# A change to a kernel

A Trainium2 kernel in raw Bass. Each change is traced through the code before it is run; then its result is given, and at the end why.

## The inputs

From the reference program:

~~~python
D_MODEL = 1024
BATCH = 1
SEQ = 256
DEPTH = 2
CTX_LEN = 256
GRID_W = 64
HEAD_DIM = 64
N_Q_HEADS = 4
N_KV_HEADS = 2
Q_PER_KV = N_Q_HEADS // N_KV_HEADS
Q_W = N_Q_HEADS * HEAD_DIM
KV_W = N_KV_HEADS * HEAD_DIM
FOURIER_GROUPS = 4
FOURIER_GROUP_W = 64
F_W = FOURIER_GROUPS * FOURIER_GROUP_W
N_BRANCH = 4
BRANCH_W = 256
IN_W = 3 * (Q_W + 2 * KV_W) + F_W + N_BRANCH * D_MODEL
Q_BLOCK = 128
WINDOW = 128
NA_KH_MAX = 8
NA_KW = 16
ROPE_THETA = 10000.0
N_EXPERTS = 16
EXPERT_FF = 1024
EC_CAPACITY = 2
N_MOD = 6
DN_ALPHA = (2 * DEPTH) ** 0.25
DN_BETA = (8 * DEPTH) ** -0.25
LN_EPS = 1e-6
RMS_EPS = 1e-6
NEG_INF = -1e30
DEEPNORM_ALPHA = (2 * DEPTH) ** 0.25
DEEPNORM_BETA = (8 * DEPTH) ** -0.25
LN_EPS_2 = 1e-5
CONV_CH = D_MODEL
CONV_WIDTH = 31
SSM_INNER = D_MODEL
SSM_HEAD_DIM = 64
SSM_HEADS = SSM_INNER // SSM_HEAD_DIM
SSM_GROUPS = 2
SSM_HPG = SSM_HEADS // SSM_GROUPS
SSM_STATE = 128
SSM_CONV = 4
SSM_CHUNK = 128
EVEN_MIX = CONV_CH + SSM_INNER
GLA_HEADS = 4
def setup_inputs(seed=0):
    out = dict(first_inputs(seed))
    for name, value in second_inputs(seed + 1).items():
        if name != "x":
            out[name + "_2"] = value
    return out
def setup_inputs(seed=0):
    import zlib
    import numpy as np
    out = dict(_drawn_inputs(seed))
    spreads = {}
    factors = {'ctx': 8.0,
     'c_ctx': 3.891,
     'b_mod': 8.0,
     'qk_gain': 8.0,
     'sink_logit': 64.0,
     'na_rpb': 8.0,
     'even_conv_b_2': 8.0,
     'even_conv_ln_g_2': 8.0,
     'even_conv_ln_b_2': 8.0,
     'even_ssm_conv_b_2': 8.0,
     'even_d_skip_2': 8.0,
     'even_ssm_norm_g_2': 8.0,
     'odd_b_gate_2': 5.736,
     'odd_head_norm_g_2': 25.251}
    for name, (base, spread) in spreads.items():
        noise = np.random.default_rng([zlib.crc32(name.encode()), seed]).standard_normal(out[name].shape)
        drawn = base * np.exp(spread * noise) if base else spread * noise
        out[name] = __import__('jax').numpy.asarray(drawn.astype(out[name].dtype))
    for name, factor in factors.items():
        out[name] = (out[name] * factor).astype(out[name].dtype)
    return out
~~~

## The kernel

This version passes the check below. Parts that the changes do not touch are left out, as marked.

~~~python
from contextlib import ExitStack
import numpy as np
import concourse.bass as bass
from concourse import mybir
F32 = mybir.dt.float32
U32 = mybir.dt.uint32
ALU = mybir.AluOpType
ACT = mybir.ActivationFunctionType
AX = mybir.AxisListType
P = 128
D = 1024
KT = D // P
S = 256
TB = S // P
UNIT = 2048
UC = UNIT // KT
RING = 8
DEPTH = 2
HD = 64
E = 16
CAP = 32
NEG = -1e30
ALPHA = float((2 * DEPTH) ** 0.25)
# ... lines 24 to 27 left out
GLA_CHUNK, GLA_TAU = 64, 16.0
# ... lines 29 to 35 left out
PARKED = sum(len(held) for _, held in PARKS)
# ... lines 37 to 39 left out
    at, out = 0, {}
# ... lines 41 to 44 left out
VEC, NVEC = columns([
    ("c", 2 * KT), ("b_mod", DEPTH * 48), ("ln1_g", DEPTH * KT), ("ln1_b", DEPTH * KT),
    ("ln2_g", DEPTH * KT), ("ln2_b", DEPTH * KT), ("ln_g", DEPTH * 3 * KT), ("ln_b", DEPTH * 3 * KT),
    ("conv_b", KT), ("conv_ln_g", KT), ("conv_ln_b", KT), ("ssm_conv_b", 12), ("ssm_norm_g", KT),
    ("b_gate", 4), ("head_norm_g", 2), ("conv_w", KT * CONV_W), ("ssm_conv_w", 12 * SSM_W),
    ("qk_gain", DEPTH * 2), ("sink", DEPTH * 4), ("d_skip", KT), ("dt_bias", 1), ("a_log", 1),
    ("w_router", DEPTH * KT * E), ("w_dt", KT * SSM_HEADS), ("w_low", KT * 32), ("w_gate2", 512)])
CON, NCON = columns([
    ("ident", P), ("eps", 2), ("mean", P), ("near", 64), ("iota", CAP), ("chunked", P), ("carry", S),
    ("causal", P), ("headmean", P), ("cos", S), ("sin", S), ("dft", 2 * P), ("seqhalf", 2 * S), ("spare", 2 * S),
    ("window", TB * S)])
FIRST = CON["causal"][0]
LATE_CON, LATE_VEC = CON["chunked"][0], VEC["w_low"][0]
# ... lines 58 to 67 stand in the diff
def constants():
    out = np.zeros((P, NCON), np.float32)
    def put(name, value):
        at, width = CON[name]
        out[:, at:at + width] = np.asarray(value, np.float64).reshape(P, width)
    p = np.arange(P)
    put("ident", np.eye(P))
    put("eps", np.broadcast_to([EPS1, EPS2], (P, 2)))
    put("mean", np.full((P, P), 1.0 / D))
# ... lines 77 to 102 left out
def units_of(w):
    k, n = w.shape
    return w.reshape(k // D, KT, P, n // UC, UC).transpose(3, 0, 2, 1, 4).reshape(-1, P, UNIT)
def weight_stream(i):
    parts, parked = [units_of(i["w_mod"][0][:, :2 * D])[[0, 4, 1, 5, 2, 6, 3, 7]]], []
    for l in range(DEPTH):
# ... lines 109 to 126 left out
    for l in range(DEPTH):
# ... lines 128 to 130 left out
        early = [xa[l]["k"][1:2]] if l else [xa[l]["v"][:1]]
# ... lines 132 to 144 left out
        at, width = VEC[name]
# ... lines 146 to 174 left out
def units_to_parks():
    before, out = 0, []
# ... lines 177 to 180 left out
class Count:
    def __init__(self, engine):
        self.engine, self.n, self.turn, self.per = engine, {}, None, {}
    def at(self, sem, more=1, less=0):
# ... lines 185 to 187 left out
        per = self.per.get(sem.name, 0)
        return value if self.turn is None or not per else self.turn * per + value
    def skip(self, sem, more):
        self.n[sem.name] = self.n.get(sem.name, 0) + more
# ... lines 192 to 195 left out
        self.count, self.times, self.per = count, times, {s.name: k for s, k in per}
# ... lines 197 to 211 left out
def build(nc, ap, out):
    units = ap["units"]
    n_units = units.shape[0] - PARKED
    with ExitStack() as ctx:
        def sb(name, *shape):
            return ctx.enter_context(nc.sbuf_tensor(name, [P, *shape], F32))
        def sem(name):
            return ctx.enter_context(nc.semaphore(name))
# ... lines 220 to 224 left out
        mod = sb("mod", DEPTH * 48, 2)
        small = sb("small", 1216)
        arena = sb("arena", 21504)
        cond = sb("cond", KT * 32)
        slots = sb("slots", MOD_SLOTS, D)
        extra = sb("extra", UC)
        ps = ctx.enter_context(nc.psum_tensor("ps", [P, 8, 512], F32))
# ... lines 232 to 239 left out
        def part(at, *shape, of=arena, rows=P):
            n = int(np.prod(shape))
            v = of[0:rows, at:at + n]
            if len(shape) == 2:
                v = v.rearrange("p (a b) -> p a b", b=shape[1])
            if len(shape) == 3:
                v = v.rearrange("p (a b c) -> p a b c", b=shape[1], c=shape[2])
            if len(shape) == 4:
                v = v.rearrange("p (a b c d) -> p a b c d", b=shape[1], c=shape[2], d=shape[3])
            return v
        def two(x):
            return x if len(x.shape) == 4 else x.rearrange("p (a b) n -> p a b n", b=2)
        ident, mean = C("ident"), C("mean")
        eps1, eps2 = C("eps")[:, 0:1], C("eps")[:, 1:2]
# ... lines 254 to 270 stand in the diff
        wide_token_sums = [part(1024 * (i % 2), 4, S, of=ring[:, 4 + i // 2, :]) for i in range(4)]
        wide_weight_sums = [[part(4 * P * i, 4, P, of=ring[:, 7 - q, :]) for i in range(4)] for q in range(2)]
        gate_blocks = gate.rearrange("p j n -> p (j n)")
        first_product_kept = small[:, 512:512 + S]
# ... lines 275 to 281 left out
        early_mem = slots[:, 0:2, :].rearrange("p a (k s) -> p (a k) s", s=S)
        staged = [part(at, TB, UC) for at in (18432, 13312, 13824)]
        y4_of = [[part(2 * D * q, 2, D, of=uflat(u)) for q in range(2)], [part(D * q, 1, D, of=uflat(u)) for q in range(2)]]
        htok = part(14336, 4, D)
# ... lines 286 to 290 left out
        wpick_of = [part(0, 4, 512, of=uflat(u)), part(5376, TB, 512)]
        spread_early = [part(LATE_VEC, 3, UC, of=vec), part(LATE_CON, 1, UC, of=con), part(0, 1, UC, of=extra),
                        part(20992, 2, UC), part(0, 1, UC, of=cond)]
        spread_rows = [part(2 * D, 4, UC, of=slots[:, :, :].rearrange("p a k -> p (a k)")),
                       part(CON["window"][0], 2, UC, of=con), part(512, 2, UC, of=small)]
        spread_late = [part(7936, 5, UC), part(CON["headmean"][0] + UNIT, 1, UC, of=con), part(512, 2, UC, of=small)]
        parked = [[part(2048, KT, UC)], [part(2048, KT, UC, of=uflat(u))], spread_rows,
                  [part(9216, KT, UC)], [part(11264, KT, UC)], [part(FIRST, KT, UC, of=con)], spread_early,
                  [part(2048, KT, UC)], [part(11264, KT, UC)], [part(16384, KT, UC)],
                  [part(2048, KT, UC, of=uflat(u))], [part(CON["headmean"][0], KT, UC, of=con)], [part(9216, KT, UC)],
                  spread_late, [h[:, :, S:]], spread_early]
        first_parked = 7
        parks_early = sum(len(pieces) for pieces in parked[:first_parked])
        parks_both = sum(len(pieces) for pieces in parked)
        rows_of = lambda pieces: [x[:, k, :] for x in pieces for k in range(x.shape[1])]
        places = iter(parked)
        parked_of = {at: {n: rows_of(next(places)) for n in held} for at, held in PARKS}
# ... lines 308 to 316 left out
        late = [[part(19456, 2, UC), part(19968, 2, UC)], [part(13312, 2, UC)]]
# ... lines 318 to 369 left out
        beta = small[0:64, 1192:1193]
        turned_logits = part(20352, S, rows=64)
        tick = small[:, 1160:1192]
        es, nsink = small[:, 1140:1148], small[:, 1148:1156]
        mx, sums, rec = small[:, 1024:1032], small[:, 1032:1040], small[:, 1040:1048]
# ... lines 375 to 379 left out
        bias_loaded = sem("bias_loaded")
# ... lines 381 to 392 left out
        u_ready = sem("modulated_ready")
# ... lines 394 to 408 left out
        branch_summed = sem("branch_summed")
        merged_step = sem("merged_step")
# ... lines 411 to 418 stand in the diff
        dve_to_pe = sem("operands_ready")
        dve_to_act = sem("arguments_ready")
# ... lines 421 to 453 left out
        tokens_summed = sem("token_blocks_summed")
        first_kept = sem("first_products_kept")
# ... lines 456 to 462 stand in the diff
        mixed_kept = sem("mixed_kept")
        hidden_ready = sem("hidden_ready")
# ... lines 465 to 474 left out
        def _(sp):
            early = VEC["ln1_g"][0]
            sp.dma_start(vec[:, 0:early], ap["vectors"][:, 0:early]).then_inc(vectors_loaded, 16)
# ... lines 478 to 488 left out
            sp.dma_start(vec[:, early:LATE_VEC], ap["vectors"][:, early:LATE_VEC]).then_inc(inputs_loaded, 16)
# ... lines 490 to 508 left out
            def rounds(lo, hi, more):
                with sp.Fori(0, (hi - lo) // RING) as i:
                    for s in range(RING):
                        fetch((lo + s) % RING, i * RING + lo + s - RING + 1 + more,
                              units[bass.ds(i * RING + lo + s, 1)].rearrange("a p n -> (a p) n"))
            for i, (lo, hi) in enumerate(zip(gaps, gaps[1:])):
                more = sum(len(held) for _, held in PARKS[:i])
# ... lines 516 to 519 left out
            norms = 5 * DEPTH + 1
# ... lines 521 to 524 left out
                sp.dma_start(out[:, lo:hi, :], h[:, lo:hi, 0:S]).then_inc(stored, 16)
            sp.wait_ge(stored, 32)
        @block.gpsimd
# ... lines 528 to 546 stand in the diff
                    pool.wait_ge(mixed, 24)
                pool.dma_start(early_mem, ap["memory"]).then_inc(memory_loaded, 16)
                def park(*places):
                    for j in places:
# ... lines 551 to 571 left out
                    pool.dma_start(ap["early_values"][l, c], staged[c]).then_inc(values_stored[c], 16)
                if l == 0:
# ... lines 574 to 586 stand in the diff
            pool.wait_ge(keys_stored, 16 * sum(hosted))
            for c in range(3):
                pool.wait_ge(values_stored[c], 16 * DEPTH)
            for l in range(DEPTH):
# ... lines 591 to 597 left out
        def _(pe):
# ... lines 599 to 613 left out
            def loop(times, body, per):
                assert body % RING == 0
                state["body"] = body
                return count.loop(times, per)
            def after_loop(times, body, products=0):
                state["unit"] += (times - 1) * body
                state["product"] += (times - 1) * products
# ... lines 621 to 671 left out
            def sums(x, n, c, g, ready, value):
# ... lines 673 to 734 left out
            def first_product(w, g, tiles):
                for kt in tiles:
                    pe.wait_ge(u_ready, at(u_ready))
# ... lines 738 to 768 left out
            def modulated(kt):
                pe.wait_ge(u_ready, at(u_ready))
# ... lines 771 to 817 left out
            def mix_branches(l, T):
                nb = T // P
                pairs = [(k, b, t) for k in range(3) for b in range(nb) for t in range(2)]
                products = state["product"]
                base = 2 * (products % 4)
                gb, wb, sb_, tb, vb = base, (base + 2) % 8, (base + 4) % 8, (base + 6) % 8, (base + 7) % 8
                before = 24 * l
                batches_before = 12 * l
                def scores(i):
                    k, b, t = pairs[i]
# ... lines 828 to 830 left out
                    else:
                        pe.wait_ge(exps_ready, before + i)
# ... lines 833 to 839 left out
                def turn(i, j):
                    k, b, t = pairs[i]
# ... lines 842 to 853 stand in the diff
                    n = i // 2
                    first = 0 if b < TB else TB
                    if t == 0 and n:
                        pe.wait_ge(mixed_kept, batches_before + n)
                    pe.wait_ge(turned_kept, 2 * (before + i) + 2)
                    for kb in range(first, 4):
                        for j in range(2):
                            last = nc.tensor.matmul(ps[j * HD:(j + 1) * HD, vb, n % 2 * S + t * P:n % 2 * S + (t + 1) * P],
                                                    val[:, kb, k * P + t * HD:k * P + (t + 1) * HD],
                                                    probT[i % 2][:, j, kb * P:(kb + 1) * P],
                                                    start=(kb == first), stop=(kb == 3))
                    last.then_inc(mixed, 1)
                def attend(i):
                    if i < len(pairs):
                        turn(i, 0)
                    if 0 < i <= len(pairs):
                        mix(i - 1)
                    if i < len(pairs):
                        turn(i, 1)
                    if i + 1 < len(pairs):
# ... lines 874 to 947 left out
            def layer(l):
# ... lines 949 to 1041 left out
                slots = CAP * nb // TB
# ... lines 1043 to 1046 left out
                beside = P // slots
                pairs = 4 // beside
# ... lines 1049 to 1055 left out
                def two_groups(turn):
                    def row_of(w, kt):
                        return w[kt] if isinstance(w, list) else w[:, kt, :]
                    def chunks(bank, lo, lhsT, kept, first):
# ... lines 1060 to 1065 left out
                        last.then_inc(units_used, beside)
# ... lines 1067 to 1080 left out
                    for half in range(TWO_GROUPS):
                        for e4 in range(GROUP):
# ... lines 1083 to 1104 left out
                            pe.wait_ge(act_to_pe, at(act_to_pe, pairs))
# ... lines 1106 to 1252 left out
            def even_mixer():
# ... lines 1254 to 1259 left out
                for c in range(4):
                    project(h, S)
                    if c == 0:
                        pe.wait_ge(keys_staged, sum(hosted))
# ... lines 1264 to 1312 left out
                pe.wait_ge(memory_loaded, 16 * (DEPTH + 1))
# ... lines 1314 to 1454 left out
        def _(act):
            count = Count(act)
            at = count.at
            def link(instruction):
                instruction.then_inc(act_step, 1)
                act.wait_ge(act_step, at(act_step))
# ... lines 1461 to 1471 left out
            def normalize(x, sq, n, tiles, gain, shift, eps, table=None):
# ... lines 1473 to 1479 left out
                A(rstd[:, 0:n], rstd[:, 0:n], ACT.Exp, scale=-0.5).then_inc(inverses_ready, 1)
                if table:
                    nc.scalar.preload_act_table_set(table)
                for kt in range(NORM_ACT):
                    if kt % 2 == 0:
                        act.wait_ge(scaled, at(scaled))
                    A(tiles[:, kt, 0:n], x[:, kt, 0:n], ACT.Identity, bias=shift[:, kt:kt + 1],
                      scale=gain[:, kt:kt + 1]).then_inc(normed, 1)
                count.skip(scaled, (KT - NORM_ACT) // 2)
                state["product"] += 1
            def shifted_normalize(x, sq, n, tiles, gain, shift, eps):
# ... lines 1491 to 1499 left out
                A(rstd[:, 0:n], rstd[:, 0:n], ACT.Exp, scale=-0.5).then_inc(inverses_ready, 1)
                for kt in range(NORM_ACT):
                    if kt % 2 == 0:
                        act.wait_ge(scaled, at(scaled))
                    A(tiles[:, kt, 0:n], x[:, kt, 0:n], ACT.Identity, bias=shift[:, kt:kt + 1],
                      scale=gain[:, kt:kt + 1]).then_inc(normed, 1)
# ... lines 1506 to 1510 left out
            A(cs[:, :, 0:2], V("c").rearrange("p (k s) -> p k s", s=2), ACT.Tanh, scale=0.5).then_inc(act_to_dve, 1)
            def load_quarter(q):
                act.dma_start(quarter[q % 2].rearrange("p k n -> p (k n)"), ap["quarters"][q]).then_inc(quarter_loaded[q % 2], 16)
            def load_bias(l):
                for hd in range(4):
                    for b in range(TB):
                        for r in range(2):
                            first = 3 - 2 * b - r
                            act.dma_start(bias[64 * r:64 * (r + 1), hd * TB + b, :].rearrange("p (r c) -> p r c", c=64),
                                          ap["neighbours"][l, hd, first:first + 4].rearrange("r p c -> p r c"))\
                                .then_inc(bias_loaded, 16)
                load_quarter(16 * l)
                load_quarter(16 * l + 1)
            act.wait_ge(conditions_loaded, 16)
            A(slots[:, 0:2, :], conditions[0], ACT.Tanh, scale=0.5).then_inc(conditions_turned, 1)
# ... lines 1526 to 1530 left out
            def mix_branches(l, T):
                pairs = [(k, b, t) for k in range(3) for b in range(T // P) for t in range(2)]
                base = 2 * (state["product"] % 4)
                gb, sb_, tb = base, (base + 4) % 8, (base + 6) % 8
                before = 24 * l
                def exps(i):
                    if i >= len(pairs):
                        return
                    k, b, t = pairs[i]
# ... lines 1540 to 1542 left out
                    for j in range(2):
                        last = A(prob[i % 2][:, j, lo:512], ps[:, sb_ + j, lo:512], ACT.Exp, scale=HD ** -0.5,
                                 bias=mx[:, q + j:q + j + 1], accum_out=sums[:, q + j:q + j + 1])
# ... lines 1546 to 1551 stand in the diff
                    lo = 0 if pairs[i][1] < TB else S
                    if i >= 2:
                        act.wait_ge(mixed, before + i - 1)
                    for j in range(2):
                        act.wait_ge(turned, 2 * (before + i) + j + 1)
                        A(probT[i % 2][:, j, lo:512], ps[:, tb, lo:512], ACT.Copy).then_inc(turned_kept, 1)
                def next_quarter(chunk):
# ... lines 1559 to 1562 left out
                    if q == 15:
                        act.wait_ge(mixed, 24)
                        act.dma_start(again, ap["tokens"]).then_inc(tokens_again, 16)
                if l == 0:
                    act.wait_ge(rotated, 2)
                    A(conditions[1], conditions[0], ACT.Copy).then_inc(conditions_moved, 1)
                for chunk in range(16):
# ... lines 1570 to 1580 stand in the diff
                        A(gate[:, :, 0:T], gate[:, :, 0:T], ACT.Tanh, scale=0.5).then_inc(gate_kept, 2)
# ... lines 1582 to 1587 stand in the diff
                            else:
                                act.wait_ge(units_used, at(units_used))
                            A(gate[:, j, 0:T], ps[:, gb + j, 0:T], ACT.Tanh, scale=0.5).then_inc(gate_kept, 1)
# ... lines 1591 to 1596 stand in the diff
                        A(gate[:, :, 0:T], ps[:, gb:gb + 2, 0:T], ACT.Tanh, scale=0.5).then_inc(gate_kept, 2)
# ... lines 1598 to 1603 stand in the diff
                        copies(chunk)
                        act.wait_ge(merged_step, done)
                        act.wait_ge(blocks_ready, at(blocks_ready))
                        A(gate[:, :, 0:T], blocks[0][:, 0:4, :].rearrange("p (a b) n -> p a (b n)", b=2), ACT.Tanh,
                          scale=0.5).then_inc(gate_kept, 2)
            def layer(l):
# ... lines 1610 to 1627 left out
                for kind in range(2):
# ... lines 1629 to 1631 left out
                    for q in range(4):
                        last = A(rtmp[32 * q:32 * (q + 1), :, :], qk[32 * (q ^ 1):32 * (q ^ 1) + 32, 4 * kind:4 * kind + 4, 0:S],
                                 ACT.Copy)
# ... lines 1635 to 1640 left out
                def stage(c):
                    act.wait_ge(units_used, at(units_used))
                    A(staged[c], ps[:, 3 if c == 1 else 7, :].rearrange("p (b n) -> p b n", n=UC), ACT.Copy)\
# ... lines 1644 to 1658 left out
                for q in range(4):
                    count.skip(gathered, 1)
                    if q % 2:
                        act.wait_ge(gathered, at(gathered, 0))
                        for j, (kt, st) in enumerate(outputs[2 * ns * q:2 * ns * (q + 1)]):
                            last = A(xs[0][:, kt, :, st * CAP:(st + 1) * CAP],
                                     ps[:, q, j * P:(j + 1) * P].rearrange("p (e n) -> p e n", n=CAP), ACT.Identity,
                                     scale=mod[:, l * 48 + 32 + kt, st:st + 1], bias=mod[:, l * 48 + 24 + kt, st:st + 1])
# ... lines 1667 to 1669 left out
                slots = CAP * nb // TB
                beside = P // slots
                pairs = 4 // beside
                def two_groups():
                    for e8 in range(TWO_GROUPS * GROUP):
# ... lines 1675 to 1678 left out
                        A(xcur[:, :, 0:slots], xs[e8 // GROUP][:, :, e4, 0:slots], ACT.Copy).then_inc(xcur_ready, 1)
                        for p in range(pairs):
                            act.wait_ge(units_used, at(units_used, beside))
# ... lines 1682 to 1710 left out
            def memory_attention(l):
# ... lines 1712 to 1720 left out
                def keep_turned(c):
                    act.wait_ge(pe_to_act, at(pe_to_act))
                    A(xpT[c], ps[:, turn_ + c % 2, :].rearrange("p (a n) -> p a n", n=S), ACT.Copy).then_inc(act_to_pe, 1)
# ... lines 1724 to 1731 left out
            def even_mixer():
# ... lines 1733 to 1735 left out
                A(dtc, dts, ACT.Exp, scale=-1.0).then_inc(act_to_dve, 1)
# ... lines 1737 to 1740 left out
                def gates(use, g):
                    if use >= 2:
                        act.wait_ge(sig_taken, use - 1)
                    A(sig[use % 2], ps[:, g:g + 2, 0:S], ACT.Tanh, scale=0.5).then_inc(act_to_dve, 1)
# ... lines 1745 to 1751 left out
                for c in range(6):
# ... lines 1753 to 1756 left out
                    A(xpad[:, 2 * c:2 * c + 2, SSM_W - 1:], ps[:, g:g + 2, 0:S], ACT.Copy).then_inc(products_taken, 1)
# ... lines 1758 to 1771 left out
                def exponents(p):
# ... lines 1773 to 1781 left out
                    A(decay[p % 2], decay[p % 2], ACT.Exp, scale=-1.0).then_inc(decay_ready, 1)
                exponents(0)
                for p in range(KT):
# ... lines 1785 to 1790 left out
                    A(xk[:, p, :], ps[:, (key_bank + p % 2) % 8, 0:S], ACT.Copy).then_inc(keys_kept, 1)
# ... lines 1792 to 1797 left out
                for c in range(KT // 2):
                    if 2 * c < NORM_ACT:
                        act.wait_ge(normed, NORM_ACT * 2 * DEPTH + 2 * c + 2)
                    else:
                        act.wait_ge(tail_normed, (KT - NORM_ACT) * (2 * DEPTH + 1))
                    A(conv[:, 2 * c:2 * c + 2, :], mixin[:, 2 * c:2 * c + 2, :], ACT.Tanh).then_inc(act_to_dve, 1)
                count.skip(units_used, 4)
            def odd_mixer():
# ... lines 1806 to 1813 left out
                A(gend, eb.rearrange("p h (c n) -> p h c n", n=GLA_CHUNK)[:, :, :, GLA_CHUNK - 1], ACT.Exp,
                  scale=1.0 / GLA_TAU).then_inc(act_to_dve, 1)
# ... lines 1816 to 1818 left out
                def gates(c):
# ... lines 1820 to 1824 left out
                    A(gmid[:, c % 2 * 2:c % 2 * 2 + 2, :], blocks[c % 2][:, 0:4, :].rearrange("p (a b) n -> p a (b n)", b=2),
                      ACT.Tanh, scale=0.5).then_inc(act_to_dve, 1)
# ... lines 1827 to 1839 left out
            for l in range(DEPTH):
# ... lines 1841 to 1846 left out
                for c in range(1, 16):
                    r = relu2[:, 2 * c:2 * c + 2, :].rearrange("p a n -> p (a n)")
                    act.wait_ge(units_used, at(units_used))
                    A(blocks[c % 2][:, 7, :], ps[:, 2 * ((state["product"] + c) % 4), 0:P], ACT.Copy).then_inc(first_kept, 1)
# ... lines 1851 to 1857 left out
        def _(dve):
            count = Count(dve)
            at = count.at
            def link(instruction):
                instruction.then_inc(dve_step, 1)
                dve.wait_ge(dve_step, at(dve_step))
# ... lines 1864 to 1872 left out
            def wide(x, shape, axis=1):
                return x.unsqueeze(axis).broadcast_to(shape)
            def normalize(x, n, tiles, gain, shift):
                g = product(0)
                dve.wait_ge(pe_to_dve, at(pe_to_dve))
                for kt in range(0, KT, 2):
                    pair = x[:, kt:kt + 2, 0:n]
                    v.tensor_tensor(pair, pair, wide(ps[:, g, 0:n], [P, 2, n]), ALU.subtract).then_inc(centred, 1)
                count.skip(squares_ready, KT // 2)
                dve.wait_ge(inverses_ready, at(inverses_ready))
                for kt in range(0, KT, 2):
                    pair = x[:, kt:kt + 2, 0:n]
                    v.tensor_tensor(pair, pair, wide(rstd[:, 0:n], [P, 2, n]), ALU.mult).then_inc(scaled, 1)
# ... lines 1886 to 1891 left out
            def shifted_normalize(x, sq, n, folded, rest, residual, less_shift, tiles, gain, shift):
# ... lines 1893 to 1902 left out
                for c in range(2):
                    v.tensor_tensor(pair[c], pair[c], wide(off, [P, 2, n]), ALU.subtract).then_inc(centred, 1)
# ... lines 1905 to 1919 left out
                def scale(c):
                    v.tensor_tensor(pair[c], pair[c], wide(off, [P, 2, n]), ALU.mult).then_inc(scaled, 1)
# ... lines 1922 to 1978 left out
            def modulate(l, chunk, streams):
                for kt in range(KT):
# ... lines 1981 to 1986 left out
                    last.then_inc(u_ready, 1)
# ... lines 1988 to 1998 left out
            def modulation(s):
# ... lines 2000 to 2005 left out
                link(v.tensor_tensor(to, sums_[:, 0, :, :, 0:2], wide(b_mod, [P, 2, 2, 2], 3), ALU.add))
                link(v.tensor_tensor(to, to, sums_[:, 1, :, :, 0:2], ALU.add))
                dve.wait_ge(tokens_loaded[s], 16)
                for kt in (2 * s, 2 * s + 1):
# ... lines 2010 to 2012 left out
                    last.then_inc(u_ready, 1)
# ... lines 2014 to 2025 left out
            for l in range(DEPTH):
                for chunk in (0, 1, 2, 4, 5):
                    b = V("b_mod")[:, l * 48 + chunk * KT:l * 48 + (chunk + 1) * KT]
                    if chunk in (1, 4) and l * 48 + chunk * KT >= 16:
                        v.tensor_scalar(b, b, 1.0, None, ALU.add)
                    if chunk in (2, 5):
# ... lines 2032 to 2042 stand in the diff
                        if merges > 4:
                            dve.wait_ge(merged_step, merges)
# ... lines 2045 to 2051 stand in the diff
            def conditions_through():
                dve.wait_ge(conditions_turned, 1)
                link(v.scalar_tensor_tensor(conditions[0], slots[:, 0:2, :], 1.0, conditions[0], ALU.add, ALU.mult))
# ... lines 2055 to 2064 left out
            def rotate(l, kind):
                x = qk[:, 4 * kind:4 * kind + 4, 0:S]
                dve.wait_ge(halves_swapped, 2 * l + kind + 1)
                v.tensor_tensor(rtmp, rtmp, wide(C("sin"), [P, 4, S]), ALU.mult)
                link(v.tensor_tensor(x, x, wide(C("cos"), [P, 4, S]), ALU.mult))
# ... lines 2070 to 2078 stand in the diff
                taken(v.tensor_copy(qk[:, 0:2, 0:T], ps[:, g:g + 2, 0:T]))
                if l == 0:
                    conditions_through()
                beside(0)
                keys_and_values(0)
                mark().then_inc(dve_to_act, 1)
                beside(1)
# ... lines 2086 to 2090 left out
                beside(2)
# ... lines 2092 to 2105 left out
                beside(3)
                keys_and_values(1)
                mark().then_inc(dve_to_act, 1)
                beside(4)
# ... lines 2110 to 2114 left out
                beside(5)
                g = product()
                taken(v.tensor_copy(qk[:, 8:10, 0:T], ps[:, g:g + 2, 0:T]))
                beside(6)
                rotate(l, 0)
                dve.wait_ge(bias_loaded, 16 * 16 * (l + 1))
                rows = bias.rearrange("p a (r c) -> p (a r) c", c=64)
                v.scalar_tensor_tensor(rows, rows, HD ** 0.5, wide(C("near"), [P, 32, 64]), ALU.mult, ALU.add)
                beside(7)
                keys_and_values(2)
                beside(8)
                g = product(0)
                dve.wait_ge(pe_to_dve, at(pe_to_dve))
                whole = branch[:, 2:4, 0:T].rearrange("p t (s n) -> p t s n", n=S)
                sums_ = ps[:, g:g + 2, 0:T].rearrange("p t (s n) -> p t s n", n=S)
                link(v.tensor_copy(whole[:, :, :, 0:HALF], sums_[:, :, :, 0:HALF]))
                link(v.tensor_tensor(whole[:, :, :, S - 1:HALF - 1:-1], whole[:, :, :, 1:HALF - 1], sums_[:, :, :, HALF:S], ALU.subtract))
                taken(v.tensor_tensor(whole[:, :, :, 1:HALF - 1], whole[:, :, :, 1:HALF - 1], sums_[:, :, :, HALF:S], ALU.add))
# ... lines 2133 to 2138 stand in the diff
                base = 2 * (state["product"] % 4)
                gb, wb, sb_, vb = base, (base + 2) % 8, (base + 4) % 8, (base + 7) % 8
                before = 24 * l
                if l == 0:
                    modulated_tiles["from"], modulated_tiles["unread"] = conditions[1], unread[1]
                def softmax(i, beside=None):
                    if i >= len(pairs):
                        if beside:
                            beside()
                        return
                    k, b, t = pairs[i]
# ... lines 2150 to 2153 left out
                    if k and b < TB:
                        seen = ps[:, sb_:sb_ + 2, 0:S]
                        mask = (wide(C("window")[:, b * S:(b + 1) * S], [P, 2, S]) if k == 1
# ... lines 2157 to 2165 left out
                    if beside:
                        beside()
# ... lines 2168 to 2176 stand in the diff
                    k, b, t = pairs[i]
                    n = i // 2
                    dve.wait_ge(mixed, before + i + 1)
                    o = 0 if k == 0 else 2 * k + 2
                    v.tensor_copy(branch[:, o:o + 2, b * P:(b + 1) * P],
                                  ps[:, vb, n % 2 * S:(n % 2 + 1) * S].rearrange("p (t n) -> p t n", n=P))\
                        .then_inc(mixed_kept, 1)
                def merge(chunk):
# ... lines 2185 to 2191 left out
                    else:
                        dve.wait_ge(merged_step, 16 * l + chunk)
                        if l == 0:
                            dve.wait_ge(unread_written, min(modulated_tiles["n"], MOD_BOTH))
# ... lines 2196 to 2228 left out
                for chunk in range(16):
# ... lines 2230 to 2252 left out
                    if l == 0:
                        if chunk == 0:
                            dve.wait_ge(conditions_moved, 1)
                        if 2 * chunk == len(pairs):
                            keep(2 * chunk - 1)
                        modulation_tiles(MOD_MIX[chunk] // 2, chunk)
                        if 2 * chunk < len(pairs):
# ... lines 2260 to 2268 left out
                        modulation_tiles(MOD_MIX[chunk] - MOD_MIX[chunk] // 2, chunk)
                    else:
                        keep(chunk - 1)
# ... lines 2272 to 2278 stand in the diff
                xs, wsel, acc, y4, wpick = xs_of[l], wsel_of[l], acc_of[l], y4_of[l], wpick_of[l]
                if l:
                    modulate(l, 0, 2)
                    dve.wait_ge(u_ready, KT * (l + 1))
                    link(v.tensor_scalar(h[:, :, 0:S], h[:, :, 0:S], ALPHA, None, ALU.mult))
                if l:
                    for c in range(3):
                        dve.wait_ge(values_stored[c], 16 * l)
# ... lines 2287 to 2292 stand in the diff
                                    .rearrange("p (k e) -> p k e", e=E),
                                    mod[:, l * 48 + 32:l * 48 + 40, st:st + 1].broadcast_to([P, KT, E]), ALU.mult)
# ... lines 2295 to 2327 left out
                v.tensor_tensor(lg, lp, wide(peak, [P, TB, ns, E], 3), ALU.subtract).then_inc(dve_to_act, 1)
                dve.wait_ge(act_to_dve, at(act_to_dve))
                link(v.tensor_reduce(sums[:, 0:nb], logit[:, 0:nb, :], AX.X, ALU.add))
                link(v.reciprocal(rec[:, 0:nb], sums[:, 0:nb]))
                v.tensor_tensor(aff[:, :, 0:ns, :], lg, wide(rec[:, 0:nb].rearrange("p (b s) -> p b s", s=ns),
# ... lines 2333 to 2360 left out
                slots = CAP * ns
# ... lines 2362 to 2391 left out
                beside = P // slots
                pairs = 4 // beside
# ... lines 2394 to 2401 left out
                def two_groups():
                    for e8 in range(TWO_GROUPS * GROUP):
# ... lines 2404 to 2408 left out
                        for p in range(pairs):
                            dve.wait_ge(units_used, at(units_used, beside + (4 if p == 0 else 0)))
# ... lines 2411 to 2459 left out
            def memory_attention(l):
# ... lines 2461 to 2478 left out
                def softmax(c):
# ... lines 2480 to 2486 left out
                    v.tensor_tensor(xp[c], xp[c], wide(rec[:, two], [P, TB, S], 2), ALU.mult).then_inc(dve_to_pe, 1)
# ... lines 2488 to 2544 left out
            def even_mixer():
# ... lines 2546 to 2651 left out
                for c in range(3):
                    dve.wait_ge(values_stored[c], 16 * DEPTH)
                dve.wait_ge(keys_stored, 16 * sum(hosted))
# ... lines 2655 to 2817 left out
def kernel(**inputs):
# ... lines 2819 to 2837 left out
    ap["late_conditions"] = nc.dram_tensor("late_conditions", (1, D), F32, kind="Internal").ap()
# ... lines 2839 to 2842 left out
~~~

## The check

Each version is built for the chip and then run in the instruction-level simulator with its race detector on. The run must end, and the outputs must be finite and agree with the reference within bounds. A version can fail by a data race, a semaphore race, a deadlock, NaN or inf, wrong values, a read of memory that it has not written, or a refusal by the build. The simulator fills memory that was never written with NaN and refuses most reads of bytes that still belong to an earlier tile.

## Change 1, to the kernel above

~~~diff
--- before.py
+++ after.py
@@ -58,10 +58,22 @@
 HALF = S // 2 + 1
 MOD_SLOTS = 3
 MOD_BOTH = 48
+MOD_EARLY = 70
 MOD_TILES = 80
+AGAIN_SLOTS = 7
+MOD_LATE = 51
+def tile_places(early, late):
+    used, last, places = {}, {}, []
+    for j in range(MOD_EARLY):
+        s = j % early if j < MOD_LATE else (j - MOD_LATE) % (early + late)
+        used[s] = used.get(s, 0) + 1
+        places.append((s, used[s], last.get(s, -1)))
+        last[s] = j
+    return places
+TILE_PLACES = tile_places(MOD_SLOTS, 6)
 MOD_PREPARE = (2, 3, 4, 2, 2, 2, 2, 0, 0)
-MOD_MIX = 12 * (1,) + 4 * (3,)
-MOD_AGAIN = (3, 4, 4, 4, 4, 4, 4, 4, 1)
+MOD_MIX = (1,) + 11 * (2,) + (3, 3, 4, 6)
+MOD_AGAIN = (0, 0, 0, 0, 0, 0, 0, 3, 4, 3)
 GATES, NARROW = 15, 35
 def slot_of(n):
     return n % (RING // 2) if GATES < n < NARROW else n % RING
@@ -254,17 +266,22 @@
         cs = cond[:, :].rearrange("p (k s) -> p k s", s=32)
         mrow = [part(20992, UC), part(20992 + UC, UC)]
         conditions = [part(18944, 2, D), part(FIRST, 2, D, of=con)]
-        late_conditions = part(13824, 1, D)
+        late_slots = [part(at, D) for at in (4096, 5120, 12800, 13824, 14848, 15872)]
+        tile_slots = [slots[:, s, :] for s in range(MOD_SLOTS)] + late_slots
         unread = [h[:, 6:8, :].rearrange("p k n -> p (k n)"), part(7680, D)]
         qk = part(0, 12, 512)
         val = part(6144, 4, 384)
         four = part(7680, 2, 512)
+        scaled_ident = part(0, 2, P, of=small)
         prob = [part(8704, 2, 512), part(9728, 2, 512)]
         gate = part(10752, 2, 512)
         quarter = [part(11776, 2, UC), part(12288, 2, UC)]
         probT = [part(12800, 2, 512), part(13824, 2, 512)]
         bias = part(14848, 8, S)
         branch = part(16896, 8, 512)
+        late_conditions = part(13824, 4, S)
+        again_slots = ([slots[:, s, :].rearrange("p (a n) -> p a n", n=S) for s in range(MOD_SLOTS)] +
+                       [h[:, 0:4, S:], h[:, 4:8, S:], branch[:, 0:4, S:], branch[:, 4:8, S:]])
         fmid = [part(12800, 2, 2 * S), part(13824, 2, 2 * S)]
         nsq = part(8704, 4, 512)
         rtmp = part(10752, 4, S)
@@ -411,8 +428,9 @@
         conditions_loaded = sem("conditions_loaded")
         conditions_stored = sem("conditions_stored")
         conditions_turned = sem("conditions_through_tanh")
+        again_loaded = [sem(f"late_modulation_tile_loaded_{s}") for s in range(AGAIN_SLOTS)]
         conditions_ready = sem("conditions_ready")
-        mod_loaded = [sem(f"modulation_tile_loaded_{s}") for s in range(MOD_SLOTS)]
+        mod_loaded = [sem(f"modulation_tile_loaded_{s}") for s in range(MOD_SLOTS + len(late_slots))]
         conditions_moved = sem("conditions_moved")
         mod_taken = sem("modulation_tiles_taken")
         unread_written = sem("unread_products_written")
@@ -456,7 +474,8 @@
         blocks_ready = sem("product_blocks_ready")
         scores_ready = sem("scores_ready")
         exps_ready = sem("exps_ready")
-        probs_ready = sem("probs_ready")
+        sums_inverted = sem("sums_inverted")
+        scales_ready = sem("diagonal_scales_ready")
         turned = sem("probs_turned")
         turned_kept = sem("turned_kept")
         mixed = sem("values_mixed")
@@ -528,19 +547,40 @@
         def _(pool):
             def modulation_tiles(lo, hi):
                 for j in range(lo, hi):
-                    if j >= MOD_SLOTS:
-                        pool.wait_ge(mod_taken, j - MOD_SLOTS + 1)
-                    pool.dma_start(slots[:, j % MOD_SLOTS, :], ap["turned_mod"][j]).then_inc(mod_loaded[j % MOD_SLOTS], 16)
+                    s, times, before = TILE_PLACES[j]
+                    if before >= 0:
+                        pool.wait_ge(mod_taken, before + 1)
+                    pool.dma_start(tile_slots[s], ap["turned_mod"][j]).then_inc(mod_loaded[s], 16)
             pool.wait_ge(inputs_loaded, 16)
             pool.dma_start(conditions[0].rearrange("p s k -> p (s k)"), bass.AP(ap["conditions"].tensor, 0, [[0, P], [1, 2 * D]]))\
                 .then_inc(conditions_loaded, 16)
             pool.wait_ge(conditions_ready, 1)
             pool.dma_start(ap["late_conditions"], conditions[0][0:1, 0, :]).then_inc(conditions_stored, 16)
-            modulation_tiles(0, MOD_BOTH)
             pool.wait_ge(conditions_stored, 16)
+            used = sum(MOD_PREPARE)
+            issued = used + MOD_SLOTS
+            modulation_tiles(0, issued)
+            for chunk in range(15):
+                used += MOD_MIX[chunk]
+                upto = min(used + (MOD_SLOTS if used < MOD_LATE else len(tile_slots)), MOD_EARLY)
+                if issued <= MOD_LATE + MOD_SLOTS < upto:
+                    pool.wait_ge(mixed, 24)
+                modulation_tiles(issued, upto)
+                issued = upto
+            modulation_tiles(issued, MOD_EARLY)
+            def again_tiles():
+                pool.wait_ge(u_ready, 2 * KT)
+                pool.wait_ge(bias_loaded, 16 * 16 * DEPTH)
+                pool.dma_start(late_conditions.rearrange("p a n -> p (a n)"), bass.AP(ap["late_conditions"].tensor, 0, [[0, P], [1, D]]))\
+                    .then_inc(conditions_loaded, 16)
+                for n in range(MOD_TILES - MOD_EARLY):
+                    if n >= AGAIN_SLOTS:
+                        pool.wait_ge(mod_taken, MOD_EARLY + n - AGAIN_SLOTS + 1)
+                    pool.dma_start(again_slots[n % AGAIN_SLOTS], ap["turned_mod"][MOD_EARLY + n].rearrange("p (a n) -> p a n", n=S))\
+                        .then_inc(again_loaded[n % AGAIN_SLOTS], 16)
             for l in range(DEPTH):
                 if l == 0:
-                    pool.wait_ge(mod_taken, MOD_BOTH)
+                    pool.wait_ge(mod_taken, MOD_EARLY)
                 if l:
                     pool.wait_ge(gate_kept, 32 * DEPTH)
                 else:
@@ -574,13 +614,11 @@
                     pool.wait_ge(normed, 2 * NORM_ACT)
                     pool.dma_start(con[:, FIRST:], ap["constants"][:, FIRST:]).then_inc(constants_again, 16)
                     park(15)
-                    pool.dma_start(late_conditions[:, 0, :], bass.AP(ap["late_conditions"].tensor, 0, [[0, P], [1, D]]))\
-                        .then_inc(conditions_loaded, 16)
                 for c in range(hosted[l]):
                     pool.wait_ge(keys_staged, 2 * l + c + 1)
                     pool.dma_start(ap["late_units"][2 * l + c], late[l][c]).then_inc(keys_stored, 16)
                 if l == 0:
-                    modulation_tiles(MOD_BOTH, MOD_TILES)
+                    again_tiles()
             pool.dma_start(h[:, :, S:], ap["memory"]).then_inc(memory_loaded, 16)
             pool.dma_start(con[:, LATE_CON:FIRST], ap["constants"][:, LATE_CON:FIRST]).then_inc(late_parts_loaded, 16)
             pool.dma_start(vec[:, LATE_VEC:], ap["vectors"][:, LATE_VEC:]).then_inc(late_parts_loaded, 16)
@@ -842,12 +880,12 @@
                     if i == 0 and j == 0:
                         pe.wait_ge(products_taken, products)
                     if j == 0:
-                        pe.wait_ge(probs_ready, before + i + 1)
+                        pe.wait_ge(scales_ready, before + i + 1)
                     if i or j:
                         pe.wait_ge(turned_kept, 2 * (before + i) + j)
                     for kb in range(0 if b < TB else TB, 4):
-                        last = nc.tensor.transpose(ps[:, tb, kb * P:(kb + 1) * P],
-                                                   prob[i % 2][:, j, kb * P:(kb + 1) * P], ident)
+                        last = nc.tensor.matmul(ps[:, tb, kb * P:(kb + 1) * P], prob[i % 2][:, j, kb * P:(kb + 1) * P],
+                                                scaled_ident[:, j, :], start=True, stop=True)
                     last.then_inc(turned, 1)
                 def mix(i):
                     k, b, t = pairs[i]
@@ -1546,6 +1584,14 @@
                     if k == 1:
                         last = A(es[:, q:q + 2], es[:, q:q + 2], ACT.Exp)
                     last.then_inc(exps_ready, 1)
+                def scales(i):
+                    if i >= len(pairs):
+                        return
+                    q = i % 2 * 2
+                    act.wait_ge(sums_inverted, before + i + 1)
+                    for j in range(2):
+                        last = A(scaled_ident[:, j, :], ident, ACT.Copy, scale=rec[:, q + j:q + j + 1])
+                    last.then_inc(scales_ready, 1)
                 def copies(i):
                     if i >= len(pairs):
                         return
@@ -1570,11 +1616,13 @@
                     done = 16 * l + chunk
                     if l == 0 and chunk:
                         exps(2 * chunk)
+                        scales(2 * chunk)
                         act.wait_ge(wide_first_ready, chunk)
                         A(first_product_kept, ps[:, gb + 1, 0:S], ACT.Copy).then_inc(wide_first_kept, 1)
                         next_quarter(chunk)
                         copies(2 * chunk)
                         exps(2 * chunk + 1)
+                        scales(2 * chunk + 1)
                         copies(2 * chunk + 1)
                         count.skip(units_used, 1)
                         act.wait_ge(gates_added, chunk)
@@ -1582,6 +1630,7 @@
                     elif l == 0:
                         for j in range(2):
                             exps(j)
+                            scales(j)
                             if j == 0:
                                 act.wait_ge(gates_summed, 1)
                                 next_quarter(chunk)
@@ -1591,6 +1640,7 @@
                             copies(j)
                     elif chunk == 0:
                         exps(chunk)
+                        scales(chunk)
                         act.wait_ge(units_used, at(units_used))
                         act.wait_ge(merged_step, done)
                         next_quarter(chunk)
@@ -1598,6 +1648,7 @@
                         copies(chunk)
                     else:
                         exps(chunk)
+                        scales(chunk)
                         act.wait_ge(units_used, at(units_used))
                         A(blocks[0][:, 7, :], ps[:, gb, 0:P], ACT.Copy).then_inc(first_kept, 1)
                         next_quarter(chunk)
@@ -2032,11 +2083,18 @@
                         v.tensor_scalar(b, b, 0.5, None, ALU.mult)
             modulated_tiles = {"n": 0, "from": conditions[0], "unread": unread[0]}
             def modulation_tiles(n, merges=0):
-                for j in range(modulated_tiles["n"], min(modulated_tiles["n"] + n, MOD_TILES)):
+                for j in range(modulated_tiles["n"], modulated_tiles["n"] + n):
                     to = 16 + j
                     scale = 0.25 if to % 48 // KT in (2, 5) else 0.5
-                    dve.wait_ge(mod_loaded[j % MOD_SLOTS], 16 * (j // MOD_SLOTS + 1))
-                    tile = slots[:, j % MOD_SLOTS, :]
+                    if j < MOD_EARLY:
+                        s, times, before = TILE_PLACES[j]
+                        dve.wait_ge(mod_loaded[s], 16 * times)
+                        tile, by = tile_slots[s], modulated_tiles["from"][:, 0, :]
+                    else:
+                        n, s = j - MOD_EARLY, (j - MOD_EARLY) % AGAIN_SLOTS
+                        dve.wait_ge(again_loaded[s], 16 * (n // AGAIN_SLOTS + 1))
+                        dve.wait_ge(conditions_loaded, 32)
+                        tile, by = again_slots[s], late_conditions
                     if j < MOD_BOTH:
                         if j:
                             dve.wait_ge(unread_written, j)
@@ -2045,7 +2103,7 @@
                         v.tensor_tensor_reduce(modulated_tiles["unread"], tile, modulated_tiles["from"][:, 1, :], scale,
                                                V("b_mod")[:, to:to + 1], ALU.mult, ALU.add, mod[:, to, 1:2])\
                             .then_inc(unread_written, 1)
-                    v.tensor_tensor_reduce(tile, tile, modulated_tiles["from"][:, 0, :], scale,
+                    v.tensor_tensor_reduce(tile, tile, by, scale,
                                            V("b_mod")[:, to:to + 1], ALU.mult, ALU.add, mod[:, to, 0:1])\
                         .then_inc(mod_taken, 1)
                 modulated_tiles["n"] += n
@@ -2070,9 +2128,6 @@
                 v.tensor_tensor(x, x, rtmp, ALU.add).then_inc(rotated, 1)
             def prepare(l, T):
                 ns = T // S
-                if l:
-                    dve.wait_ge(conditions_loaded, 32)
-                    modulated_tiles["from"] = late_conditions
                 def beside(place):
                     modulation_tiles((MOD_AGAIN if l else MOD_PREPARE)[place])
                 g = product()
@@ -2133,6 +2188,8 @@
                 state["product"] += 2
                 taken(mark(), 2)
                 rotate(l, 1)
+                if l:
+                    beside(9)
             def mix_branches(l, T):
                 nb = T // P
                 pairs = [(k, b, t) for k in range(3) for b in range(nb) for t in range(2)]
@@ -2168,9 +2225,7 @@
                     dve.wait_ge(exps_ready, at(exps_ready))
                     if k == 1:
                         link(v.tensor_tensor(sums[:, q:q + 2], sums[:, q:q + 2], es[:, q:q + 2], ALU.add))
-                    link(v.reciprocal(rec[:, q:q + 2], sums[:, q:q + 2]))
-                    pr = prob[i % 2][:, :, lo:512]
-                    v.tensor_tensor(pr, pr, wide(rec[:, q:q + 2], [P, 2, 512 - lo], 2), ALU.mult).then_inc(probs_ready, 1)
+                    v.reciprocal(rec[:, q:q + 2], sums[:, q:q + 2]).then_inc(sums_inverted, 1)
                 def keep(i):
                     if i < 0 or i >= len(pairs) or i % 2 == 0:
                         return
@@ -2272,7 +2327,7 @@
                     count.skip(units_used, 1)
                 merge(15)
                 if l == 0:
-                    modulation_tiles(MOD_BOTH - sum(MOD_PREPARE) - sum(MOD_MIX), 16)
+                    modulation_tiles(MOD_EARLY - sum(MOD_PREPARE) - sum(MOD_MIX), 16)
             def layer(l):
                 T = 512 if l == 0 else S
                 nb, ns = T // P, T // S
@@ -2287,6 +2342,7 @@
                 prepare(l, T)
                 if l:
                     dve.wait_ge(keys_stored, 16 * hosted[0])
+                    dve.wait_ge(mod_taken, MOD_TILES)
                 mix_branches(l, T)
                 for st in range(ns):
                     v.tensor_tensor(wr[:, :, st, 0:E], V("w_router")[:, l * KT * E:(l + 1) * KT * E]
~~~

### Trace

1. Hunks in order.
 - Constants: MOD_EARLY 70, AGAIN_SLOTS 7, MOD_LATE 51, TILE_PLACES, new MOD_MIX and MOD_AGAIN.
 - Buffers: six `late_slots` in arena, `tile_slots`, `scaled_ident` at small[0:256], `late_conditions` reshaped at 13824, seven `again_slots` (3 in slots, 2 in h, 2 in branch).
 - Semaphores: `again_loaded` x7, `mod_loaded` x9, `sums_inverted` and `scales_ready` in place of `probs_ready`.
 - Pool: tile issue by chunk, then `again_tiles()` for tiles 70..79.
 - PE: the transpose against ident becomes a matmul against `scaled_ident` into bank tb.
 - ACT: `scales(i)` writes the scaled diagonals.
 - DVE: `modulation_tiles` picks slot, semaphore and condition; `softmax` ends at the reciprocal; `beside(9)`, a tail of early tiles, and a wait on `mod_taken` 80.

2. Totals of tiles. MOD_PREPARE sums to 17. MOD_MIX is 1+22+16=39, so 56. The tail call takes 70-56=14, reaching 70. MOD_AGAIN gives 3+4+3=10 at places 7, 8 and 9, so 80 by intent.

3. Pool issue in layer 0. `used`=17, `issued`=20. Chunk 0: used 18, upto 21. Chunk 11: used 40, upto 43. Chunk 14: used 50, which is below 51, so upto is 53. The guard `issued <= MOD_LATE + MOD_SLOTS < upto` needs upto above 54, so `pool.wait_ge(mixed, 24)` is never emitted. The last call issues 53..69. Tiles 54..59 have before=-1 and go to the late slots at 4096, 5120, 12800, 13824, 14848 and 15872, over qk, probT and bias. Is that a race with the attention of layer 0?

4. Tile 53 uses slot (53-51)%9=2, whose last tile is 50, so Pool first waits `mod_taken` >= 51. The DVE has taken 50 tiles by the end of chunk 14, so 51 comes in chunk 15. Before that, at chunk 12, `if 2 * chunk == len(pairs): keep(2 * chunk - 1)` runs keep(23), which waits `mixed` >= 24. Tile 54 is issued after that Pool wait, so the missing guard is replaced by `mod_taken` 51. PE's qk and probT reads and the DVE's bias reads precede it.

5. Slot recurrences on early tiles. Tile 60 uses slot 0, before=51, waits 52. Tile 69 uses slot 0, before=60, waits 61. The DVE takes 50..55 in chunk 15 and 56..69 in the tail, always in order, so no cycle appears. `times` counts each slot's loads, matching `16 * times`.

6. Attention data. prob is [q, key] as lhsT and the diagonal is [q, q], so the output is [key, q] times 1/sum per q: the same value as before. M=128, N=128 in SBUF, output fp32 in one bank. `start=True` for each kb clears bits of the bank only, and every block is complete in one matmul.

7. Is `scaled_ident` overwritten while PE reads it? In layer 0 `scales(2c+1)` follows `copies(2c)`, which waits `turned` for both j. The next chunk's scales follow `copies(2c+1)`. In layer 1 the next chunk's scales follow `copies(chunk)`. PE reads only after `scales_ready` >= before+i+1. rec of pair i is rewritten at i+2, after `exps_ready` of i+2, which ACT raises after scales(i). Prob is likewise protected by `turned`. Other users of small[0:256] are left out.

8. The DVE helper in layer 1. For j >= 70 the loop body runs `n, s = j - MOD_EARLY, (j - MOD_EARLY) % AGAIN_SLOTS`. Here n is the function's argument, and after the loop stands `modulated_tiles["n"] += n`. Does the counter survive? The range was evaluated already, so the trip count holds, but the increment is the last j-70.

9. Run. Places 0..6 pass n=0: empty range, counter 70. beside(7), n=3: j=70,71,72; n ends at 2; counter 72. beside(8), n=4: j=72,73,74,75; n ends at 5; counter 77. beside(9), n=3: j=77,78,79. Tile 72 is processed twice and tile 76 never. For j < 70 n is not rebound, so layer 0 is correct.

10. `mod_taken` receives 3+4+3=10 increments, reaching 80, so `dve.wait_ge(mod_taken, MOD_TILES)` is met and nothing hangs.

11. Pool against this. Load n=9 (tile 79) goes to slot 9%7=2 = slots[:,2,:], after waiting `mod_taken` >= 70+9-7+1=73. That value is reached by the first processing of tile 72. The second processing, in beside(8), waits only `again_loaded[2]` >= 16*(2//7+1)=16, met since the first load. It then reads slots[:,2,:] and writes the product in place, `tensor_tensor_reduce(tile, tile, by, ...)`. The DMA of tile 79 writes the same bytes and nothing orders the two. This is a race in both the read and the write. Other DVE waits, such as `unread_written` or `conditions_loaded`, say nothing of load 9.

12. Further results of the same line. mod column 88 is recomputed from a product or from tile 79. Column 92 (layer 1, chunk 5, kt 4) lane 0 is not written by any printed line, and the final scale of layer 1 reads it. That use comes after prepare, later than the race.

13. Remaining: `late_conditions` 13824..14848 overlaps probT[1], yet ACT's copies in layer 1 need `sums_inverted`, which follows the DVE wait on 80. It also overlaps staged[2]. Pool's u_ready 16 precedes the DVE's `values_stored` wait, and what orders `load_bias(1)` is left out, so that stays open. The h and branch halves from S: are not printed as used in layer 1's prepare.

14. Ranking: the certain fault is the clobbered n. It is first met as the unordered DVE access of slots[:,2,:] in beside(8) against Pool's load of tile 79; the read of unwritten mod column 92 would follow. The forecast is a data race.

Verdict before the run: it fails with a data race (chance of passing: 4 in 100).

### Result

The version failed with a data race.

~~~text
RaceCondition: Single-core race (core 0)
READ(slots) without proper synchronization with prior op WRITE(slots) that updates late_modulation_tile_loaded_2 to 32, but this READ only waited on late_modulation_tile_loaded_2 >= 16. The prior op is SDMA packets on SWDGE queue 0 (qPoolDynamic) engines 0,1,2,3,4,5,6,7,8,9,10,11,12,13,14,15 (#107 on engine 0).
Prior Instruction I-727 :  PL DMACopy wait:S[modulation_tiles_taken]>=73 out=[dt.float32@slots_set+2048:[[3072, 128], [1, 1024]]] in=[dt.float32@turned_mod_set+10354688:[[1024, 128], [1, 1024]]] queue=qPoolDynamic mode=Copy oob_is_err=True cce_op=AluOpType.bypass single_packet=False ant_dge_precooked=False  update:S[late_modulation_tile_loaded_2]+=16
Current Instruction I-15246 : DVE TENSOR_TENSOR_REDUCE wait:S[conditions_loaded]>=32 out=[dt.float32@slots_set+2048:[[3072, 128], [1, 1024]], dt.float32@mod_set+176:[[192, 128], [1, 1]]] in=[dt.float32@slots_set+2048:[[3072, 128], [1, 1024]], dt.float32@arena_set+13824:[[21504, 128], [1, 1024]], dt.float32@vec_set+104:[[1792, 128], [1, 1]], 0.25] isa_opcode=174 verify=True op_name=TENSOR_TENSOR_REDUCE rd1_en=True subdim=0 shape=CustomDveShape.TTSS imm2=0.0 row=1 perf_max=0 stateful=False 
~~~

## Trying a fix

Steps 8, 9 and 11 found this fault. The current instruction is the second processing of tile 72: out=mod+176 is column 88 lane 0, and its wait of 16 belongs to load 2, while the prior write, waiting for 73, is tile 79's load. The loop's `n` needs its own name.

~~~diff
--- before.py
+++ after.py
@@ -2092,6 +2092,6 @@
                         tile, by = tile_slots[s], modulated_tiles["from"][:, 0, :]
                     else:
-                        n, s = j - MOD_EARLY, (j - MOD_EARLY) % AGAIN_SLOTS
-                        dve.wait_ge(again_loaded[s], 16 * (n // AGAIN_SLOTS + 1))
+                        late_tile, s = j - MOD_EARLY, (j - MOD_EARLY) % AGAIN_SLOTS
+                        dve.wait_ge(again_loaded[s], 16 * (late_tile // AGAIN_SLOTS + 1))
                         dve.wait_ge(conditions_loaded, 32)
                         tile, by = again_slots[s], late_conditions
~~~

With `n` left as the argument, the counter goes 70, 73, 77, 80: each late tile is taken once, and tile 79 waits for 32 on its slot. Column 92 is written as well. The patch adds no wait and no space. What remains is a second fault hidden by the first: `late_conditions` over probT and `staged[2]`, or `again_slots` in branch and h against left-out lines. That risk is moderate. Chance of passing: 82 in 100.

The patched version passed the check.

The run confirms the forecast: with `late_tile` in place of `n` the version passes, and the hidden second fault that the forecast feared, resting on left-out lines, did not appear; the patched version was not run on a chip. The patch cures the fault. It adds no wait and gives up no part of the change. The unreachable `pool.wait_ge(mixed, 24)` could be dropped separately; no run tested that.

## Why change 1 failed

The message reports a read and a write of the same bytes with no order between them. A read must either be ordered after the write, as by a wait for its count, or be ordered before it; the first handling of tile 72 is ordered before the load of tile 79, and the second has neither order. The Trainium skill's page "DMA: Bandwidth & Descriptors" says that a DMA's data has landed only at the full completion count.

Before the change, the loop body assigned no `n`, so each call added its own argument to the counter and took each tile once.

By the code a chip would be harmed too (not run): column 92 is never computed, and column 88 is computed again from overwritten data.

The trace in hindsight. The forecast of a data race was right. Steps 8 to 11 decided it, and the message bears them out.

Step 12's unwritten column 92 has the same cause and is mended in the patched version. The doubts of step 13, what orders `load_bias(1)` and the load over `staged[2]`, rested on left-out lines. The patched version keeps those lines, and the check passes with them. The never-emitted `mixed` guard of step 3 also stays in the patched version, where the order traced in step 4 covers it.

To carry over. When a loop body gains new assignments, check each assigned name against the function's arguments and any use after the loop, then run the running counter over several calls. A tile handled twice can read a slot that its first handling has already released to the next load.
